# A change to a kernel

A Trainium2 kernel in raw Bass for eight cores. Each change is traced through the code before it is run; then its result is given, and at the end why.

## The inputs

From the reference program:

~~~python
D_MODEL = 2048
BATCH = 8
SEQ = 2048
DEPTH = 1
HEAD_DIM = 64
N_Q_HEADS = D_MODEL // HEAD_DIM
N_KV_HEADS = 4
GQA_GROUP = N_Q_HEADS // N_KV_HEADS
WINDOW = 128
GLA_HEADS = 4
GLA_DK = (D_MODEL // 2) // GLA_HEADS
GLA_DV = D_MODEL // GLA_HEADS
GLA_GATE_RANK = 16
GLA_GATE_NORMALIZER = 16.0
GLA_CHUNK = 64
FFN_HIDDEN = ((8 * D_MODEL // 3 + 255) // 256) * 256
RMS_EPS = 1e-6
MASK_VALUE = -1e30
IN_WIDTHS = (
    N_Q_HEADS * HEAD_DIM,
    N_KV_HEADS * HEAD_DIM,
    N_KV_HEADS * HEAD_DIM,
    GLA_HEADS * GLA_DK,
    GLA_HEADS * GLA_DK,
    GLA_HEADS * GLA_DV,
    GLA_GATE_RANK,
    GLA_HEADS * GLA_DV,
    D_MODEL,
    D_MODEL,
)
D_IN = sum(IN_WIDTHS)
kernel_name = "hybrid_swa_sink_gla_swiglu_block"
def setup_inputs(seed: int = 0) -> dict:
    key = jax.random.key(seed)
    ks = jax.random.split(key, 14)
    f32 = jnp.float32
    def normal(k, shape, scale):
        return jax.random.normal(k, shape, f32) * scale
    return {
        "x": jax.random.normal(ks[0], (BATCH, SEQ, D_MODEL), f32),
        "norm1_w": 1.0 + normal(ks[1], (DEPTH, D_MODEL), 0.02),
        "w_in": normal(ks[2], (DEPTH, D_MODEL, D_IN), D_MODEL ** -0.5),
        "gla_gate_w2": normal(ks[3], (DEPTH, GLA_GATE_RANK, GLA_HEADS * GLA_DK), GLA_GATE_RANK ** -0.5),
        "gla_gate_b": normal(ks[4], (DEPTH, GLA_HEADS * GLA_DK), 0.02),
        "attn_sinks": normal(ks[5], (DEPTH, N_Q_HEADS), 0.5),
        "gla_norm_w": 1.0 + normal(ks[6], (DEPTH, GLA_DV), 0.02),
        "w_out": normal(ks[7], (DEPTH, D_MODEL, D_MODEL), D_MODEL ** -0.5),
        "norm2_w": 1.0 + normal(ks[8], (DEPTH, D_MODEL), 0.02),
        "w_ffn_gate": normal(ks[9], (DEPTH, D_MODEL, FFN_HIDDEN), D_MODEL ** -0.5),
        "w_ffn_up": normal(ks[10], (DEPTH, D_MODEL, FFN_HIDDEN), D_MODEL ** -0.5),
        "w_ffn_down": normal(ks[11], (DEPTH, FFN_HIDDEN, D_MODEL), FFN_HIDDEN ** -0.5),
        "final_norm_w": 1.0 + normal(ks[12], (D_MODEL,), 0.02),
    }
~~~

## The kernel

This version passes the check below. Parts that the changes do not touch are left out, as marked.

~~~python
import numpy as np
import concourse.bass as bass
import concourse.mybir as mybir
from collections import deque
from concourse.bass_utils import run_bass_kernel_spmd
F32 = mybir.dt.float32
BF16 = mybir.dt.bfloat16
AF = mybir.ActivationFunctionType
ALU = mybir.AluOpType
AX = mybir.AxisListType
D = 2048
T = 2048
HT = 1024
NTL = HT // 128
KC = D // 128
FF = 5632
HC = FF // 128
DIN = 12816
O_AQ, O_AK, O_AV, O_GQ, O_GK, O_GV, O_GLR, O_GR, O_GA, O_GB = (
    0, 2048, 2304, 2560, 3584, 4608, 6656, 6672, 8720, 10768)
EPS = 1e-6
NEG = -30000.0
KB = 1024
CELLS = 8
PIECES = (8, 8, 7, 7, 7, 7)
POFF = (0, 8, 16, 23, 30, 37)
LAST = len(PIECES) - 1
FIRST = ([((O_AV, 256), (O_GLR, 16)), KC * 272], [((O_AK, 256),), KC * 256], [((O_AQ, 512),), KC * 512],
         [((O_GA, 512),), KC * 512])
class Signal:
    def __init__(self, nc, name, values, step=1):
        self.sem = nc.alloc_semaphore(name=name)
        self.name = name
        self.step = step
        self.n = 0
        self.values = values.setdefault(name, {})
        self.final = values["final"]
    def up(self, key):
        self.n += self.step
        assert not self.final or self.values[key] == self.n, (self.name, key)
        self.values[key] = self.n
        return self.sem, self.step
    def at(self, key):
        return self.values[key] if self.final else self.values.get(key, self.step)
class Queue:
    def __init__(self, engine):
        self.e = engine
        self.seen = {}
    def wait_ge(self, sig, key):
        v = sig.at(key)
        if self.seen.get(sig.name, 0) < v:
            self.e.wait_ge(sig.sem, v)
            self.seen[sig.name] = v
def sb(nc, name, off, shape, dt):
    n = 1
    for s in shape:
        n *= s
    flat = nc.alloc_sbuf_tensor_at(name, [128, n], dt, offset=off)[:, :]
    if len(shape) == 1:
        return flat
    if len(shape) == 2:
        return flat.rearrange("p (a b) -> p a b", a=shape[0])
    return flat.rearrange("p (a b c) -> p a b c", a=shape[0], b=shape[1])
NBIG, NUP, NDN = 30, HC, 4 * len(PIECES)
NHALF = NBIG + NUP + NDN
NLOADS = 2 * NHALF
def cells_of(i):
    half, n = divmod(i, NHALF)
    ring = 4 - 4 * half
    if n < NBIG:
        c = 2 * ((n + 2 * half) % 4)
        return c, c + 1
    if n < NBIG + NUP:
        return ring + (n - NBIG) % 4,
    return (ring + n - NBIG - NUP) % CELLS,
def turned_by_dma(h, t):
    return h < 3 or t < 4
def banks_of(u):
    return (0, 1, 2, 3) if u % 2 == 0 else (4, 5, 6, 7)
def make_plan():
    plan = []
    put = plan.append
# ... lines 83 to 85 left out
    def bank(pool, *freed):
        lst = pools[pool]
        b = lst[turn[pool] % len(lst)]
        turn[pool] += 1
        return b, hold(b, *freed)
    def hold(b, *freed):
        before, held[b] = held[b], freed
        return before
# ... lines 94 to 96 left out
    def load():
        i = count["load"]
        if i == NLOADS or any(cell_busy[c] for c in cells_of(i)):
            return False
        put(("load", i, sum([cell_freed[c] for c in cells_of(i)], ())))
        for c in cells_of(i):
            cell_busy[c] = True
        count["load"] = i + 1
        return True
    def take():
        i = count["take"]
        count["take"] = i + 1
        return i
    def done_with(i, key):
        free_cells(cells_of(i), key)
    def free_cells(cells, key):
        for c in cells:
            cell_busy[c], cell_freed[c] = False, (key,)
        while load():
            pass
    chain_q, side_q, par = deque(), deque(), []
    def step(q):
        while q:
            try:
                next(q[0])
                return
            except StopIteration:
                q.popleft()
    def step_all():
        for gen in list(par):
            try:
                next(gen)
            except StopIteration:
                par.remove(gen)
    def tick():
        step(chain_q)
        step(side_q)
        step_all()
    def drain_par():
        while par:
            step_all()
    def drain(q):
        while q:
            for _ in q.popleft():
                pass
    def spaced(gen):
        for _ in gen:
            yield
            yield
    def sleep(n):
        for _ in range(n):
            yield
    def turned(norm, half, t, qs):
        for q in qs:
            b, prev = bank("s", ("d_nm", ("x", norm, half, t, q)))
            put(("turn", norm, half, t, q, b, prev))
    def norm1_tile(t):
        put(("n1_sq", 0, t))
        yield
        put(("n1_sc", 0, t))
        yield
        turned(1, 0, t, range(2))
        yield
    def norm1_next():
        yield from sleep(24)
        ready = ()
        for tiles, after in (((0,), (2,)), ((1,), (3,)), ((2,), (4,)), ((3,), (5,)), ((4, 5), (6, 7)), ((6, 7), ())):
            for u in tiles:
                put(("n1_sq", 1, u))
                yield
            for u in ready:
                put(("x_mul", u))
            yield
            for u in tiles:
                put(("n1_sc", 1, u))
                yield
            for u in tiles:
                for q in range(4):
                    put(("x_turn", u, q))
                    yield
            yield from sleep(21 - 6 * len(tiles))
            for u in after:
                put(("x_load", 1, u))
            yield
            yield
            ready = tiles
        for u in ready:
            put(("x_mul", u))
        yield
    def norm2_tile(half, t):
        put(("n2_sc", half, t))
        yield
        turned(2, half, t, (0, 1))
        yield
    def glr_tile(half, t):
        yield
        yield
        b, prev = bank("s", ("a_pj", ("glr", half, t)))
        put(("glr", half, t, b, prev))
        yield
    def w2_split():
        for i in range(5):
            put(("w2", i))
            yield
            if i == 0:
                yield
    def attention(half):
        n = 32
        for i in range(n + 3):
            if 0 <= i - 3:
                put(("at_mask", half, i - 3))
            if 0 <= i - 1 < n:
                put(("at_sum", half, i - 1))
            if i < n:
                prev = sum([hold(b, ("d_at", ("sel", half, i))) for b in (3, 4, 5, 6)], ())
                put(("at_score", half, i, prev))
            yield
            if i < n:
                put(("at_exp", half, i))
            if 0 <= i - 3:
                prev = hold(7, ("d_at", ("out", half, i - 3)))
                put(("at_pv", half, i - 3, prev))
            if 0 <= i - 1 < n:
                put(("at_turn", half, i - 1))
            yield
    gate_bank = ["s"]
    def gates_pre(half, h, tb):
        for dk in range(2):
            key = (half, h, tb, dk)
            b, prev = bank(gate_bank[0], ("a_gt", ("l",) + key))
            put(("gt_mm", half, h, tb, dk, b, prev))
            yield
        put(("gt_log", half, h, tb))
        yield
        put(("gt_sub", half, h, tb))
        for dk in range(2):
            yield
            put(("gt_scan", half, h, tb, dk))
        yield
        put(("gt_mid", half, h, tb))
        yield
    def gates_side(half, h):
        yield from gates_pre(half, h, 0)
        put(("gt_eg", half, h, 0))
        put(("gt_ei", half, h, 0))
        yield
        yield from gates_pre(half, h, 1)
    def chain_pair(half, h, t0):
        def c1(t):
            ba, pa = bank("s", ("d_ch", ("am", half, h, t)))
            bk, pk = (None, None) if turned_by_dma(h, t) else bank("s", ("a_ch", ("kt", half, h, t)))
            put(("c1", half, h, t, ba, pa, bk, pk))
        def c2(t):
            bo, po = bank("s", ("d_ch", ("G", half, h, t)))
            b0, p0 = bank("s", ("d_ch", ("S", half, h, t, 0)))
            b1, p1 = bank("s", ("d_ch", ("S", half, h, t, 1)))
            put(("c2", half, h, t, bo, po, (b0, b1), (p0, p1)))
            if turned_by_dma(h, t):
                put(("G_turn", half, h, t))
        def c3(t):
            b, p = (None, None) if turned_by_dma(h, t) else bank("s", ("d_ch", ("mT", half, h, t)))
            put(("c3", half, h, t, b, p))
# ... lines 259 to 284 left out
        for tb in range(2):
# ... lines 286 to 299 left out
        def settle():
            drain(chain_q)
            gate_bank[0] = "s"
            if h == 0 and half == 0:
                put(("v_prev",))
            if h + 1 < 4:
                side_q.append(gates_side(half, h + 1))
            put(("s_init", half, h))
            put(("k_turn", half, h))
# ... lines 309 to 367 left out
        def classic(sub, tb):
            n = 2 * tb + sub
            bg, pg = bank("m", ("a_ff", ("s", half, n)))
            put(("fg", half, n, sub, tb, ig, bg, pg))
            tick()
            bu, pu = bank("m", ("d_ff", (half, sub, tb)))
            put(("fu", half, n, sub, tb, iu, bu, pu))
            if (sub, tb) == (1, 1):
                done_with(ig, ("p_ff", ("g", half, n)))
                done_with(iu, ("p_ff", ("u", half, n)))
            tick()
# ... lines 379 to 403 left out
        up = u % 2
# ... lines 405 to 410 left out
        def product(m, b, first):
            put(("prod", half, u, m, i, b, done[b] if first else (), first))
            if m % 2:
                tick()
        def w_sum(name):
            if u + 1 < NUP:
                put(("w_sum", half, u + 1, name))
# ... lines 418 to 438 left out
    def final_first(t):
        put(("f_sum", 0, t))
        for g in range(4):
            put(("f_ld", t, g))
            yield
        yield from sleep(2)
        for g in range(4):
            put(("f_sc", t, g))
            yield
            put(("f_st", t, g))
        yield from sleep(3)
    def scale_last():
        for g in range(3):
            put(("t_pre", g))
            yield
    def tail_last(t):
        put(("f_sum", 1, t))
        put(("t_last", t))
        yield
    def tail_tile(t):
        put(("f_sum", 1, t))
        yield
        put(("t_tile", t))
        if t in (0, 1):
            yield
            put(("t_ld", t + 2))
# ... lines 465 to 511 left out
    norm1 = [norm1_tile(t) for t in range(NTL)]
    def norm_step(t, n=1):
        if t < NTL:
            for _ in range(n):
                next(norm1[t])
# ... lines 517 to 521 left out
    for half in range(2):
# ... lines 523 to 525 left out
        iv, ik = take(), take()
        if half == 0:
            norm_step(0)
            norm_step(1)
            for _ in range(3):
                load()
            norm_step(0, 2)
            norm_step(1)
        for t in range(NTL):
            if half == 0:
                norm_step(t + 2)
                norm_step(t + 1)
                norm_step(t + 2)
            b, prev = bank("m", ("a_pj", ("v", half, t)))
            put(("v", half, t, iv, b, prev))
            par.append(glr_tile(half, t))
            tick()
        for tb in range(2):
            for kp in range(2):
                b, prev = bank("m", ("d_k", (1, half, tb, kp)), ("a_pj", ("k", 0, half, tb, kp)))
# ... lines 546 to 554 left out
        for kvh in range(4):
            iq, ig = take(), take()
            for tb in range(2):
# ... lines 558 to 562 left out
                    tick()
                for pr in range(4):
                    b, prev = bank("m", ("a_pj", ("g", half, kvh, tb, pr)))
                    put(("g", half, kvh, tb, pr, ig, b, prev))
                    if pr == 3 and tb == 1:
                        done_with(ig, ("p_pj", ("g", half, kvh, tb, pr)))
                    if (kvh, tb, pr) == (0, 0, 1):
                        chain_q.append(attention(half))
                    tick()
            if kvh == 1:
                gate_bank[0] = "m"
                side_q.append(spaced(gates_side(half, 0)))
        drain(side_q)
# ... lines 576 to 582 left out
def build_program(nc, values):
    def din(name, shape):
        return nc.dram_tensor(name, list(shape), F32, kind="ExternalInput").ap()
# ... lines 586 to 601 left out
    out = nc.dram_tensor("out", [T, D], F32, kind="ExternalOutput").ap()
    hd = nc.dram_tensor("hd", [T, D], F32, kind="Internal").ap()
    w2d = nc.dram_tensor("w2d", [96, 1024], BF16, kind="Internal").ap()
    sd = nc.dram_tensor("sd", [4, 128, 1024], F32, kind="Internal").ap()
# ... lines 606 to 612 left out
    def at(off, shape, dt):
        n = 4 if dt == F32 else 2
        for s in shape:
            n *= s
        assert off + n <= 212736, (off, shape)
        names[0] += 1
        return off, n, names[0], shape, dt
    def alloc(name, off, shape, dt):
        off, _, i, shape, dt = at(off, shape, dt)
        return sb(nc, "%s%d" % (name, i), base + off, shape, dt)
# ... lines 623 to 638 left out
    XO = C0 + 64 * KB
    X = alloc("X", XO, [KC, HT], BF16)
    MT = XO + 32 * KB
    mT = alloc("mT", MT, [KC, HT], BF16)
    M0 = MT + 32 * KB
# ... lines 644 to 646 left out
    kT = [alloc("kT", M0 + o_ * KB, [HT], BF16) for o_ in (44, 46, 36, 38)]
    vT = alloc("vT", M0 + 8 * KB, [NTL, 256], BF16)
    a_sel = alloc("a_sel", M0 + 12 * KB, [8, 128], F32)
    a_P = [alloc("a_P", M0 + o_ * KB, [8, 128], BF16) for o_ in (16, 18, 68)]
    a_q = [alloc("a_q", M0 + o_ * KB, [4, 512], BF16) for o_ in (40, 20)]
    a_sg = [alloc("a_sg", M0 + o_ * KB, [4, 512], BF16) for o_ in (32, 24)]
    a_tmp = [alloc("a_tmp", M0 + o_ * KB, [512], F32) for o_ in (28, 30)]
    a_pc = [alloc("a_pc", M0 + o_ * KB, [8, 128], BF16) for o_ in (0, 70)]
    a_pp = alloc("a_pp", M0 + 2 * KB, [8, 128], BF16)
    a_sm = [alloc("a_sm", M0 + 4 * KB + 256 * j, [2, 8], F32) for j in range(4)]
    a_sd = [alloc("a_sd", M0 + 5 * KB + 256 * j, [5, 8], F32) for j in range(4)]
    nsink = alloc("nsink", M0 + 6 * KB, [32], F32)
    Sst = [alloc("Sst", M0 + 4 * KB * j, [2, 512], F32) for j in range(2)]
    Sbf = [alloc("Sbf", M0 + 8 * KB + 2 * KB * j, [2, 512], BF16) for j in range(2)]
    g_v = [alloc("g_v", M0 + (12 + j) * KB, [512], BF16) for j in range(4)]
    g_rs = [alloc("g_rs", M0 + (16 + j) * KB, [512], BF16) for j in range(4)]
    g_tmp = [alloc("g_tmp", M0 + (20 + 2 * j) * KB, [512], F32) for j in range(2)]
    g_S2 = [alloc("g_S2", M0 + (24 + 2 * j) * KB, [512], F32) for j in range(2)]
# ... lines 665 to 693 left out
    xs = [dict([(n, alloc("xs", C0 + (32 * h + 8 + 8 * j) * KB, [8, 512], BF16)) for j, n in enumerate("ABC")],
               D=xq[0, 1], E=xq[1, 0]) for h in range(2)]
# ... lines 696 to 703 left out
    ps = [nc.alloc_psum_tensor("ps%d" % i, [128, 512], F32) for i in range(3)]
    psS = nc.alloc_psum_tensor("psS", [128, 4, 512], F32)
    ps += [psS[:, i, :] for i in range(4)]
    ps.append(nc.alloc_psum_tensor("ps7", [128, 512], F32))
    sview = psS[:, :, :].rearrange("p b (c k) -> p (b c) k", c=2)
    def turned8(b):
        return ps[b][:, :].bitcast(BF16).rearrange("p (a b) -> p a b", a=8)
    def turned_view(b):
        return ps[b][:, 0:256].bitcast(BF16).rearrange("p (a b) -> p a b", a=4)
    def flat(ap):
        return ap.rearrange("p a b -> p (a b)")
    def col(j):
        return stat[:, j:j + 1]
    def norm_cols(norm, t):
        j = {1: 0, 2: 24, "f": 48, "g": 72}[norm] + 3 * t
        return col(j), col(j + 1), col(j + 2)
    def xbuf(half, t):
        return xn0[t] if half == 0 else xnr[t % 2]
    def hview(half, t, g):
        r0 = half * HT + t * 128
        return hd[r0:r0 + 128, g * 512:(g + 1) * 512]
    def oview(half, t, g):
        r0 = half * HT + t * 128
        return out[r0:r0 + 128, g * 512:(g + 1) * 512]
# ... lines 728 to 733 left out
        for kvh in range(1, 4):
# ... lines 735 to 750 left out
    def weights(i):
        c = cells_of(i)
        return wsl[c[0] // 2] if len(c) == 2 else wcl[c[0]]
    def slot_cols(i, n):
        return weights(i)[:, 0:KC * n].rearrange("p (k c) -> p k c", k=KC)
    def w_quarter(i, r, c):
        return slot_cols(i, 256)[:, 8 * r:8 * r + 8, 128 * c:128 * c + 128]
    def w_extra(half, u, name):
        return wx[half][(3 * u + "ADE".index(name)) % 4]
    def ff_load(half, u):
        return half * NHALF + NBIG + u
    def sig(name, step=1):
        return Signal(nc, name, values, step)
    def dsig(name):
        return Signal(nc, name, values, 16)
    p_tr, p_pj, p_at, p_ch, p_wo, p_ff, p_dn = [sig(s) for s in (
        "p_tr", "p_pj", "p_at", "p_ch", "p_wo", "p_ff", "p_dn")]
    a_nm, a_pj, a_at, a_gt, a_gl, a_ch, a_wo, a_ff, a_dn, a_fin = [sig(s) for s in (
        "a_nm", "a_pj", "a_at", "a_gt", "a_gl", "a_ch", "a_wo", "a_ff", "a_dn", "a_fin")]
    d_c, d_nm, d_k, d_at, d_w2, d_gt, d_gl, d_ch, d_wo, d_ff, d_dn, d_fin, d_xs, d_ws = [sig(s) for s in (
        "d_c", "d_nm", "d_k", "d_at", "d_w2", "d_gt", "d_gl", "d_ch", "d_wo", "d_ff", "d_dn", "d_fin", "d_xs", "d_ws")]
    g_rs_, g_sp, g_sg, g_at, g_mi, g_gb, g_ch, g_ff, g_fin = [sig(s) for s in (
        "g_rs", "g_sp", "g_sg", "g_at", "g_mi", "g_gb", "g_ch", "g_ff", "g_fin")]
    l_c = [dsig("l_c%d" % i) for i in range(6)]
    l_x = [dsig("l_x%d" % i) for i in range(8)]
    l_xr = [dsig("l_xr%d" % i) for i in range(2)]
    l_w = [dsig("l_w%d" % i) for i in range(CELLS)]
    l_f = [dsig("l_f%d" % i) for i in range(4)]
    s_f = [dsig("s_f%d" % i) for i in range(4)]
    l_w2r, s_w2, l_w2, l_gn, l_fn = [dsig(s) for s in ("l_g2r", "s_g2", "l_g2", "l_gn", "l_fn")]
    x_at = [dsig("x_at%d" % i) for i in range(2)]
    x_kt = [dsig("x_kt%d" % i) for i in range(2)]
    x_G = [dsig("x_G%d" % i) for i in range(2)]
    x_n = [dsig("x_n%d" % i) for i in range(2)]
    l_S = [dsig("l_S%d" % i) for i in range(2)]
    s_S = [dsig("s_S%d" % i) for i in range(2)]
    l_h = [dsig("l_h%d" % i) for i in range(8)]
# ... lines 788 to 794 left out
    def tensor_program(pe):
        on = Queue(pe)
        def bank_free(prev):
            for s, key in prev:
                on.wait_ge(signals[s], key)
        def loaded(i):
            on.wait_ge(l_w[cells_of(i)[0]], (i, len(loads[i]) - 1))
        def group(o, lhs, rhs, n=KC):
            for k in range(n):
                ins = pe.matmul(o, lhsT=lhs(k), rhs=rhs(k), start=k == 0, stop=k == n - 1)
            return ins
        def turned4(tv, src, n=4):
            for j in range(n):
                ins = pe.transpose(out=tv[:, j, :], in_=src(j), identity=identb)
            return ins
        def feat(i, c0, tb, b, n=512):
            w = slot_cols(i, n)
            return group(ps[b][:, :], lambda k: w[:, k, c0:c0 + 128], lambda k: X[:, k, tb * 512:(tb + 1) * 512])
        def tok(i, n, t, b):
            w = slot_cols(i, n)
            return group(ps[b][:, 0:n], lambda k: X[:, k, t * 128:(t + 1) * 128], lambda k: w[:, k, 0:n])
        def x_block(norm, half, tb):
            for t in range(tb * 4, tb * 4 + 4):
                on.wait_ge(d_nm, ("x", norm, half, t, 1))
        for kind, *st in plan:
# ... lines 820 to 833 left out
            elif kind == "glr":
                half, t, b, prev = st
                on.wait_ge(g_sp, (half, t, 4))
                bank_free(prev)
                pe.transpose(out=turned_view(b)[0:96, 0, :], in_=gst[t % 4], identity=identb).then_inc(
                    *p_tr.up(("glr", half, t)))
            elif kind == "k":
# ... lines 841 to 845 left out
            elif kind in ("q", "g"):
                half, kvh, tb, pr, i, b, prev = st
                loaded(i)
                bank_free(prev)
                feat(i, pr * 128, tb, b).then_inc(*p_pj.up((kind, half, kvh, tb, pr)))
            elif kind == "at_score":
                half, i, prev = st
# ... lines 853 to 860 left out
                for pr in range(4):
                    for hf in range(2):
                        hs = slice(hf * 64, hf * 64 + 64)
                        o = ps[3 + hf * 2 + pr // 2]
                        c0 = (pr % 2) * 256
                        q = a_q[tb][hs, pr, n * 128:(n + 1) * 128]
                        if gb > 0:
                            ins = pe.matmul(o[:, c0:c0 + 256], lhsT=q, rhs=kT[kvh][hs, (gb - 1) * 128:(gb + 1) * 128],
                                            start=True, stop=True)
                        else:
                            if half == 1:
                                pe.matmul(o[:, c0:c0 + 128], lhsT=q, rhs=kprev[hs, kvh, :], start=True, stop=True)
                            ins = pe.matmul(o[:, c0 + 128:c0 + 256], lhsT=q, rhs=kT[kvh][hs, 0:128], start=True,
                                            stop=True)
                ins.then_inc(*p_at.up(("score", half, i)))
            elif kind == "at_pv":
                half, i, prev = st
                kvh, tb, n = i // 8, i // 4 % 2, i % 4
                gb = tb * 4 + n
                on.wait_ge(d_at, ("mask", half, i))
                bank_free(prev)
                blocks = []
                if gb > 0:
                    blocks.append((vT[:, gb - 1, kvh * 64:(kvh + 1) * 64], a_pp))
                elif half == 1:
                    on.wait_ge(g_mi, "v_prev")
                    blocks.append((vprev[:, kvh, :], a_pp))
                blocks.append((vT[:, gb, kvh * 64:(kvh + 1) * 64], a_pc[i % 2]))
                for j, (v, p) in enumerate(blocks):
                    for hf in range(2):
                        ins = pe.matmul(ps[7][hf * 64:hf * 64 + 64, :], lhsT=v, rhs=p[:, hf * 4:hf * 4 + 4, :],
                                        start=j == 0, stop=j == len(blocks) - 1)
                ins.then_inc(*p_at.up(("pv", half, i)))
            elif kind == "gt_mm":
                half, h, tb, dk, b, prev = st
# ... lines 896 to 901 left out
                pe.matmul(ps[b][:, :], lhsT=w2S[0:96, h * 256 + dk * 128:h * 256 + (dk + 1) * 128],
                          rhs=glrS[0:96, tb * 512:(tb + 1) * 512], start=True, stop=True).then_inc(
                    *p_ch.up(("gt", half, h, tb, dk)))
            elif kind in ("gq", "gk"):
# ... lines 906 to 1008 left out
    def scalar_program(act):
        on = Queue(act)
        on.wait_ge(d_c, "pconst")
        act.activation(out=ssb[:, 0:1], in_=pconst[:, 0:1], func=AF.Square).then_inc(*a_nm.up("table"))
        for kind, *st in plan:
# ... lines 1014 to 1043 left out
            elif kind == "q":
                half, kvh, tb, pr, i, b, prev = st
                on.wait_ge(p_pj, ("q", half, kvh, tb, pr))
                act.copy(out=a_q[tb][:, pr, :], in_=ps[b][:, :]).then_inc(*a_pj.up(("q", half, kvh, tb, pr)))
            elif kind == "g":
                half, kvh, tb, pr, i, b, prev = st
                on.wait_ge(p_pj, ("g", half, kvh, tb, pr))
                if (kvh, tb, pr) >= (0, 0, 2):
                    before = (half, kvh, tb, pr - 2) if pr >= 2 else (half, kvh - (tb == 0), 1 - tb, pr + 2)
                    on.wait_ge(g_sg, before)
                act.activation(out=a_tmp[pr % 2], in_=ps[b][:, :], func=AF.Tanh, scale=0.5).then_inc(
                    *a_pj.up(("g", half, kvh, tb, pr)))
            elif kind == "at_score":
                half, i, prev = st
                on.wait_ge(p_at, ("score", half, i))
                if i > 0:
                    on.wait_ge(a_at, ("P", half, i - 1))
                if half == 0 and i % 8 == 0:
                    ins = act.activation(out=a_sel, in_=sview[:, :, 128:256], func=AF.Copy, scale=0.0, bias=NEG)
                else:
                    ins = act.activation(out=a_sel, in_=sview[:, :, 0:128], func=AF.Copy)
                ins.then_inc(*a_at.up(("sel", half, i)))
            elif kind == "at_exp":
                half, i = st
                on.wait_ge(d_at, ("neg", half, i))
                if i >= 3:
                    on.wait_ge(x_at[(i - 3) % 2], (half, i - 3))
                for h in range(8):
                    ins = act.activation(out=a_P[i % 3][:, h, :], in_=a_sel[:, h, :], func=AF.Exp, scale=0.125,
                                         bias=a_sm[i % 4][:, 1, h:h + 1])
                ins.then_inc(*a_at.up(("P", half, i)))
                on.wait_ge(d_at, ("sd", half, i))
                act.activation(out=a_sd[i % 4][:, 1, :], in_=a_sd[i % 4][:, 0, :], func=AF.Exp).then_inc(
                    *a_at.up(("sd", half, i)))
            elif kind == "gt_mm":
                half, h, tb, dk, b, prev = st
                on.wait_ge(d_gt, ("m", half, h, tb, dk))
                if (h, tb) > (0, 0):
                    on.wait_ge(d_gt, ("mid", half) + ((h, 0) if tb else (h - 1, 1)))
                    on.wait_ge(a_gt, ("c", half) + ((h, 0) if tb else (h - 1, 1)))
                act.activation(out=gl[:, dk, :], in_=ps[b][:, :], func=AF.Abs,
                               bias=gbias[:, h * 2 + dk:h * 2 + dk + 1]).then_inc(*a_gt.up(("l", half, h, tb, dk)))
            elif kind == "gt_log":
                half, h, tb = st
                on.wait_ge(a_gt, ("l", half, h, tb, 1))
                act.activation(out=flat(gl), in_=flat(gl), func=AF.Exp, scale=-1.0).then_inc(
                    *a_gt.up(("e", half, h, tb)))
                on.wait_ge(a_gt, ("e", half, h, tb))
                act.activation(out=flat(gl), in_=flat(gl), func=AF.Ln, bias=1.0).then_inc(
                    *a_gt.up(("n", half, h, tb)))
            elif kind == "gt_eg":
                half, h, tb = st
                on.wait_ge(d_gt, ("mid", half, h, tb))
                if (h, tb) > (0, 0):
                    on.wait_ge(d_gl, ("q", half) + ((h, 0) if tb else (h - 1, 1)) + (1,))
                act.activation(out=flat(eg), in_=flat(gm), func=AF.Exp, scale=1.0 / 16).then_inc(
                    *a_gt.up(("g", half, h, tb)))
            elif kind == "gt_ei":
                half, h, tb = st
                if (h, tb) > (0, 0):
                    on.wait_ge(d_gl, ("k", half) + ((h, 0) if tb else (h - 1, 1)) + (1,))
                act.activation(out=flat(ei), in_=flat(gm), func=AF.Exp, scale=-1.0 / 16).then_inc(
                    *a_gt.up(("i", half, h, tb)))
                if h >= 2:
# ... lines 1108 to 1228 left out
    def vector_program(dve):
        on = Queue(dve)
        tt, stt, ts = dve.tensor_tensor, dve.scalar_tensor_tensor, dve.tensor_scalar
        def out_rows(half, hc):
            if half == 1 and hc >= 36:
                for j in range(4):
                    on.wait_ge(s_f[j], NTL - 1)
        for kind, *st in plan:
            if kind == "init":
                dve.memset(pconst, -0.5).then_inc(*d_c.up("pconst"))
                on.wait_ge(l_c[1], 0)
                for j, dst in enumerate((identb, tri, trip, triq)):
                    ins = dve.tensor_copy(out=dst, in_=cst_tmp[:, j, :])
                ins.then_inc(*d_c.up("cst"))
            elif kind == "n1_sc":
                half, t = st
                on.wait_ge(g_rs_, (1, half, t))
# ... lines 1246 to 1254 left out
            elif kind == "turn":
                norm, half, t, q, b, prev = st
                on.wait_ge(p_tr, (norm, half, t, q))
                on.wait_ge(l_c[0 if norm == 1 else 2], 0)
                w = nw[:, norm - 1, q * 8:(q + 1) * 8].unsqueeze(2).to_broadcast([128, 8, 128])
                tt(out=X[:, q * 8:(q + 1) * 8, t * 128:(t + 1) * 128], in0=turned8(b), in1=w,
# ... lines 1261 to 1300 left out
            elif kind == "at_score":
# ... lines 1302 to 1305 left out
                mq = triq.bitcast(mybir.dt.uint16).unsqueeze(1).to_broadcast([128, 8, 128])
                dve.copy_predicated(a_sel, mq, sview[:, :, 128:256]).then_inc(*d_at.up(("sel", half, i)))
                on.wait_ge(d_at, ("sel", half, i))
                dve.tensor_reduce(out=sm[:, 0, :], in_=a_sel, axis=AX.X, op=ALU.max).then_inc(
                    *d_at.up(("max", half, i)))
                on.wait_ge(d_k, ("sink", half))
                on.wait_ge(d_at, ("max", half, i))
                stt(out=sm[:, 1, :], in0=sm[:, 0, :], scalar=-0.125, in1=nsink[:, kvh * 8:(kvh + 1) * 8], op0=ALU.mult,
                    op1=ALU.min).then_inc(*d_at.up(("neg", half, i)))
                on.wait_ge(d_at, ("neg", half, i))
                if i >= 4:
                    on.wait_ge(g_at, (half, i - 4))
                tt(out=sd_[:, 0, :], in0=sink[:, kvh * 8:(kvh + 1) * 8], in1=sm[:, 1, :], op=ALU.add).then_inc(
                    *d_at.up(("sd", half, i)))
            elif kind == "at_sum":
                half, i = st
                sd_ = a_sd[i % 4]
                on.wait_ge(a_at, ("sd", half, i))
                dve.tensor_reduce(out=sd_[:, 2, :], in_=a_P[i % 3], axis=AX.X, op=ALU.add).then_inc(
                    *d_at.up(("u1", half, i)))
                on.wait_ge(d_at, ("u1", half, i))
                tt(out=sd_[:, 3, :], in0=sd_[:, 2, :], in1=sd_[:, 1, :], op=ALU.add).then_inc(
                    *d_at.up(("u2", half, i)))
                on.wait_ge(d_at, ("u2", half, i))
                dve.reciprocal(out=sd_[:, 4, :], in_=sd_[:, 3, :]).then_inc(*d_at.up(("sum", half, i)))
            elif kind == "at_mask":
                half, i = st
                gb = i // 4 % 2 * 4 + i % 4
                pc = a_pc[i % 2]
                on.wait_ge(x_at[i % 2], (half, i))
                if half * NTL + gb > 0:
                    if i > 0:
                        on.wait_ge(p_at, ("pv", half, i - 1))
                    tt(out=a_pp, in0=pc, in1=trip.unsqueeze(1).to_broadcast([128, 8, 128]), op=ALU.mult).then_inc(
                        *d_at.up(("prev", half, i)))
                    on.wait_ge(d_at, ("prev", half, i))
                tt(out=pc, in0=pc, in1=tri.unsqueeze(1).to_broadcast([128, 8, 128]), op=ALU.mult).then_inc(
                    *d_at.up(("mask", half, i)))
            elif kind == "at_pv":
                half, i, prev = st
                kvh, tb, n = i // 8, i // 4 % 2, i % 4
                t_ = (tb * 4 + n) * 128
                on.wait_ge(p_at, ("pv", half, i))
                on.wait_ge(g_sg, (half, kvh, tb, 3))
                tt(out=mT[:, kvh * 4:(kvh + 1) * 4, t_:t_ + 128], in0=ps[7][:, :].rearrange("p (a b) -> p a b", a=4),
                   in1=a_sg[tb][:, :, n * 128:(n + 1) * 128], op=ALU.mult).then_inc(*d_at.up(("out", half, i)))
            elif kind == "gt_mm":
                half, h, tb, dk, b, prev = st
                on.wait_ge(p_ch, ("gt", half, h, tb, dk))
                on.wait_ge(l_c[4], 0)
                if (h, tb) > (0, 0):
                    on.wait_ge(a_gt, ("c", half) + ((h, 0) if tb else (h - 1, 1)))
                ts(out=gm[:, dk, :], in0=ps[b][:, :], scalar1=gbias[:, h * 2 + dk:h * 2 + dk + 1], scalar2=0.0,
                   op0=ALU.add, op1=ALU.min).then_inc(*d_gt.up(("m", half, h, tb, dk)))
            elif kind == "gt_sub":
                half, h, tb = st
                on.wait_ge(a_gt, ("n", half, h, tb))
                on.wait_ge(d_gt, ("m", half, h, tb, 1))
                tt(out=flat(gm), in0=flat(gm), in1=flat(gl), op=ALU.subtract).then_inc(*d_gt.up(("s", half, h, tb)))
            elif kind == "gt_scan":
                half, h, tb, dk = st
                on.wait_ge(g_mi, ("scan", half))
                on.wait_ge(d_gt, ("s", half, h, tb))
                dve.tensor_tensor_scan(out=gl[:, dk, :], data0=scanm, data1=gm[:, dk, :], initial=0.0, op0=ALU.mult,
                                       op1=ALU.add).then_inc(*d_gt.up(("c", half, h, tb, dk)))
            elif kind == "gt_mid":
                half, h, tb = st
                on.wait_ge(d_gt, ("c", half, h, tb, 1))
                v = flat(gl).rearrange("p (a b) -> p a b", a=8)
                tt(out=flat(gm).rearrange("p (a b) -> p a b", a=8), in0=v,
                   in1=v[:, :, 63:64].to_broadcast([128, 8, 128]), op=ALU.subtract).then_inc(
                    *d_gt.up(("mid", half, h, tb)))
            elif kind == "gq":
                half, h, tb, dk, i, b, prev = st
                on.wait_ge(p_pj, ("gq", half, h, tb, dk))
                on.wait_ge(a_gt, ("g", half, h, tb))
                stt(out=qd[:, dk, tb * 512:(tb + 1) * 512], in0=ps[b][:, :], scalar=1.0 / 16, in1=eg[:, dk, :],
                    op0=ALU.mult, op1=ALU.mult).then_inc(*d_gl.up(("q", half, h, tb, dk)))
# ... lines 1384 to 1407 left out
            elif kind == "c2":
                half, h, t, bo, po, bu, pu = st
                on.wait_ge(a_gt, ("c", half, h, t // 4))
                for dk in range(2):
                    S = Sst[h % 2][:, dk, :]
# ... lines 1413 to 1422 left out
            elif kind == "c3":
                half, h, t, b, prev = st
                mv = mT[:, h * 4:(h + 1) * 4, t * 128:(t + 1) * 128]
                if not turned_by_dma(h, t):
                    on.wait_ge(p_ch, ("G", half, h, t))
                    G = turned_view(b)
                else:
                    on.wait_ge(x_G[t % 2], (half, h, t))
                    G = g_GT[t % 2]
# ... lines 1432 to 1573 left out
    def gpsimd_program(pool):
        on = Queue(pool)
        tt, ts, copy = pool.tensor_tensor, pool.tensor_scalar, pool.tensor_copy
        def rstd(cols, n, f, key):
            ss, mean, r = cols
            ts(out=mean, in0=ss, scalar1=f / n, scalar2=f * EPS, op0=ALU.mult, op1=ALU.add).then_inc(
                *g_rs_.up(("mean",) + key))
            on.wait_ge(d_c, "pconst")
            on.wait_ge(g_rs_, ("mean",) + key)
            tt(out=r, in0=mean, in1=pconst[:, 0:1], op=ALU.pow).then_inc(*g_rs_.up(key))
        for kind, *st in plan:
# ... lines 1585 to 1668 left out
            elif kind == "at_sum":
                half, i = st
                P = a_P[i % 3]
# ... lines 1672 to 1727 left out
    def sync_program(sp):
        on = Queue(sp)
        for kind, *st in plan:
            if kind == "init":
                sp.dma_start(out=nw[:, 0, :], in_=n1).then_inc(*l_c[0].up(0))
                sp.dma_start(out=cst_tmp, in_=cst).then_inc(*l_c[1].up(0))
                sp.dma_start(out=nw[:, 1, :], in_=n2).then_inc(*l_c[2].up(0))
                sp.dma_start(out=sink, in_=sink_l).then_inc(*l_c[3].up(0))
                sp.dma_start(out=gbias, in_=gb_d).then_inc(*l_c[4].up(0))
                sp.dma_start(out=w2m, in_=w2m_d).then_inc(*l_c[5].up(0))
            elif kind == "w2_load":
                on.wait_ge(s_w2, 0)
                on.wait_ge(x_n[0], (NTL - 2, 3))
                sp.dma_start(out=w2S[0:96, :], in_=w2d).then_inc(*l_w2.up("w2"))
            elif kind == "gnw":
                half, = st
                if half == 1:
                    on.wait_ge(a_dn, (0, 31))
                sp.dma_start(out=gnws, in_=gnw).then_inc(*l_gn.up(half))
            elif kind == "w2":
                i, = st
                if i == 0:
                    sp.dma_start(out=wt[0][0:96, :], in_=w2r).then_inc(*l_w2r.up(0))
                elif i == 4:
                    on.wait_ge(d_w2, "w2")
                    sp.dma_start(out=w2d, in_=w2S[0:96, :]).then_inc(*s_w2.up(0))
            elif kind == "at_turn":
                half, i = st
                on.wait_ge(g_at, (half, i))
                if i >= 2:
                    on.wait_ge(p_at, ("pv", half, i - 2))
                sp.dma_start_transpose(out=a_pc[i % 2], in_=flat(a_P[i % 3])).then_inc(*x_at[i % 2].up((half, i)))
            elif kind == "x_turn":
                t, q = st
                on.wait_ge(d_nm, ("sc", 1, 1, t))
                sp.dma_start_transpose(out=X[:, q * 4:(q + 1) * 4, t * 128:(t + 1) * 128],
                                       in_=xnr[t % 2][:, q * 512:(q + 1) * 512]).then_inc(*x_n[t % 2].up((t, q)))
            elif kind == "k_turn":
                half, h = st
                on.wait_ge(d_at, ("out", half, 31))
                for tb in range(2 if turned_by_dma(h, NTL - 1) else 1):
                    on.wait_ge(d_gl, ("k", half, h, tb, 1))
                    if h > 0:
                        on.wait_ge(p_ch, ("u", half, h - 1, tb * 4 + 3, 1))
                    for dk in range(2):
                        sp.dma_start_transpose(out=g_kt[tb][:, :, dk * 128:(dk + 1) * 128],
                                               in_=ki[:, dk, tb * 512:(tb + 1) * 512]).then_inc(
                            *x_kt[tb].up((half, h, dk)))
            elif kind == "G_turn":
# ... lines 1777 to 1780 left out
                elif h > 0:
                    on.wait_ge(d_ch, ("mT", half, h - 1, t + 6))
                sp.dma_start_transpose(out=g_GT[t % 2], in_=g_G[t % 2]).then_inc(*x_G[t % 2].up((half, h, t)))
            elif kind == "s_init":
                half, h = st
# ... lines 1786 to 1893 left out
def build_nc():
    values = {"final": False}
    build_program(bass.Bass("TRN2", target_bir_lowering=False), values)
    values["final"] = True
    nc = bass.Bass("TRN2", target_bir_lowering=False)
    build_program(nc, values)
    return nc
def _consts():
    j = np.arange(128)[:, None]
    i = np.arange(128)[None, :]
    cst = np.zeros((128, 4, 128), np.float32)
    cst[:, 0, :] = np.eye(128, dtype=np.float32)
    cst[:, 1, :] = np.where(j <= i, 1.0, 0.0)
    cst[:, 2, :] = np.where(j > i, 1.0, 0.0)
    cst[:, 3, :] = np.where(i <= j, 1.0, 0.0)
    return cst
def _w2m():
    m = np.zeros((128, 4), np.float32)
    for blk, piece in enumerate((0, 1, 2, 0, 1, 0)):
        m[blk * 16:(blk + 1) * 16, piece] = 1.0
    return m
def _col_layout(v):
    return np.ascontiguousarray(np.asarray(v, np.float32).reshape(KC, 128).T)
def _run(w, cols):
    b = np.concatenate([w[:, c:c + n] for c, n in cols], axis=1).reshape(KC, 128, -1)
    return np.ascontiguousarray(b.transpose(1, 0, 2).reshape(128, -1))
def make_in_maps(inputs, ncores=8):
# ... lines 1921 to 1926 left out
    shared = {
# ... lines 1928 to 1938 left out
        "w2r": np.ascontiguousarray(np.tile(f(inputs["gla_gate_w2"])[0], (6, 1))),
# ... lines 1940 to 1949 left out
def kernel(**inputs):
    nc = build_nc()
    in_maps = make_in_maps(inputs, 8)
    res = run_bass_kernel_spmd(nc, in_maps, core_ids=list(range(8)))
    return np.stack([np.asarray(r["out"], dtype=np.float32) for r in res.results], axis=0)
~~~

## The check

Each version is built for the chip and then run in the instruction-level simulator with its race detector on. The run must end, and the outputs must be finite and agree with the reference within bounds. A version can fail by a data race, a semaphore race, a deadlock, NaN or inf, wrong values, a read of memory that it has not written, or a refusal by the build. The simulator fills memory that was never written with NaN and refuses most reads of bytes that still belong to an earlier tile.

## Change 1, to the kernel above

~~~diff
--- before.py
+++ after.py
@@ -155,8 +155,9 @@
         yield
         put(("n1_sc", 0, t))
         yield
-        turned(1, 0, t, range(2))
-        yield
+        for q in range(2):
+            turned(1, 0, t, (q,))
+            yield
     def norm1_next():
         yield from sleep(24)
         ready = ()
@@ -202,9 +203,9 @@
                 yield
     def attention(half):
         n = 32
-        for i in range(n + 3):
-            if 0 <= i - 3:
-                put(("at_mask", half, i - 3))
+        for i in range(n + 4):
+            if 0 <= i - 4:
+                put(("at_mask", half, i - 4))
             if 0 <= i - 1 < n:
                 put(("at_sum", half, i - 1))
             if i < n:
@@ -213,9 +214,9 @@
             yield
             if i < n:
                 put(("at_exp", half, i))
-            if 0 <= i - 3:
-                prev = hold(7, ("d_at", ("out", half, i - 3)))
-                put(("at_pv", half, i - 3, prev))
+            if 0 <= i - 4:
+                prev = hold(7, ("d_at", ("out", half, i - 4)))
+                put(("at_pv", half, i - 4, prev))
             if 0 <= i - 1 < n:
                 put(("at_turn", half, i - 1))
             yield
@@ -223,7 +224,7 @@
     def gates_pre(half, h, tb):
         for dk in range(2):
             key = (half, h, tb, dk)
-            b, prev = bank(gate_bank[0], ("a_gt", ("l",) + key))
+            b, prev = bank(gate_bank[0], ("d_gt", ("m",) + key))
             put(("gt_mm", half, h, tb, dk, b, prev))
             yield
         put(("gt_log", half, h, tb))
@@ -529,13 +530,14 @@
             norm_step(1)
             for _ in range(3):
                 load()
-            norm_step(0, 2)
+            norm_step(0, 3)
             norm_step(1)
         for t in range(NTL):
             if half == 0:
                 norm_step(t + 2)
                 norm_step(t + 1)
                 norm_step(t + 2)
+                norm_step(t + 1)
             b, prev = bank("m", ("a_pj", ("v", half, t)))
             put(("v", half, t, iv, b, prev))
             par.append(glr_tile(half, t))
@@ -566,7 +568,7 @@
                     put(("g", half, kvh, tb, pr, ig, b, prev))
                     if pr == 3 and tb == 1:
                         done_with(ig, ("p_pj", ("g", half, kvh, tb, pr)))
-                    if (kvh, tb, pr) == (0, 0, 1):
+                    if (kvh, tb, pr) == (0, 0, 0):
                         chain_q.append(attention(half))
                     tick()
             if kvh == 1:
@@ -651,11 +653,11 @@
     a_q = [alloc("a_q", M0 + o_ * KB, [4, 512], BF16) for o_ in (40, 20)]
     a_sg = [alloc("a_sg", M0 + o_ * KB, [4, 512], BF16) for o_ in (32, 24)]
     a_tmp = [alloc("a_tmp", M0 + o_ * KB, [512], F32) for o_ in (28, 30)]
-    a_pc = [alloc("a_pc", M0 + o_ * KB, [8, 128], BF16) for o_ in (0, 70)]
+    a_pc = [alloc("a_pc", M0 + o_ * KB, [8, 128], BF16) for o_ in (0, 70, 6)]
     a_pp = alloc("a_pp", M0 + 2 * KB, [8, 128], BF16)
-    a_sm = [alloc("a_sm", M0 + 4 * KB + 256 * j, [2, 8], F32) for j in range(4)]
-    a_sd = [alloc("a_sd", M0 + 5 * KB + 256 * j, [5, 8], F32) for j in range(4)]
-    nsink = alloc("nsink", M0 + 6 * KB, [32], F32)
+    a_sm = [alloc("a_sm", M0 + 4 * KB + 64 * j, [2, 8], F32) for j in range(4)]
+    a_sd = [alloc("a_sd", M0 + 4 * KB + 256 + 192 * j, [5, 8], F32) for j in range(4)]
+    nsink = alloc("nsink", M0 + 5 * KB, [32], F32)
     Sst = [alloc("Sst", M0 + 4 * KB * j, [2, 512], F32) for j in range(2)]
     Sbf = [alloc("Sbf", M0 + 8 * KB + 2 * KB * j, [2, 512], BF16) for j in range(2)]
     g_v = [alloc("g_v", M0 + (12 + j) * KB, [512], BF16) for j in range(4)]
@@ -778,7 +780,7 @@
     l_f = [dsig("l_f%d" % i) for i in range(4)]
     s_f = [dsig("s_f%d" % i) for i in range(4)]
     l_w2r, s_w2, l_w2, l_gn, l_fn = [dsig(s) for s in ("l_g2r", "s_g2", "l_g2", "l_gn", "l_fn")]
-    x_at = [dsig("x_at%d" % i) for i in range(2)]
+    x_at = [dsig("x_at%d" % i) for i in range(3)]
     x_kt = [dsig("x_kt%d" % i) for i in range(2)]
     x_G = [dsig("x_G%d" % i) for i in range(2)]
     x_n = [dsig("x_n%d" % i) for i in range(2)]
@@ -865,8 +867,10 @@
                         c0 = (pr % 2) * 256
                         q = a_q[tb][hs, pr, n * 128:(n + 1) * 128]
                         if gb > 0:
-                            ins = pe.matmul(o[:, c0:c0 + 256], lhsT=q, rhs=kT[kvh][hs, (gb - 1) * 128:(gb + 1) * 128],
-                                            start=True, stop=True)
+                            for r in (0, 64):
+                                k0 = (gb - 1) * 128 + r
+                                ins = pe.matmul(o[r:r + 64, c0 + r:c0 + r + 192], lhsT=q[:, r:r + 64],
+                                                rhs=kT[kvh][hs, k0:k0 + 192], start=True, stop=True)
                         else:
                             if half == 1:
                                 pe.matmul(o[:, c0:c0 + 128], lhsT=q, rhs=kprev[hs, kvh, :], start=True, stop=True)
@@ -885,7 +889,7 @@
                 elif half == 1:
                     on.wait_ge(g_mi, "v_prev")
                     blocks.append((vprev[:, kvh, :], a_pp))
-                blocks.append((vT[:, gb, kvh * 64:(kvh + 1) * 64], a_pc[i % 2]))
+                blocks.append((vT[:, gb, kvh * 64:(kvh + 1) * 64], a_pc[i % 3]))
                 for j, (v, p) in enumerate(blocks):
                     for hf in range(2):
                         ins = pe.matmul(ps[7][hf * 64:hf * 64 + 64, :], lhsT=v, rhs=p[:, hf * 4:hf * 4 + 4, :],
@@ -1067,7 +1071,7 @@
                 half, i = st
                 on.wait_ge(d_at, ("neg", half, i))
                 if i >= 3:
-                    on.wait_ge(x_at[(i - 3) % 2], (half, i - 3))
+                    on.wait_ge(x_at[i % 3], (half, i - 3))
                 for h in range(8):
                     ins = act.activation(out=a_P[i % 3][:, h, :], in_=a_sel[:, h, :], func=AF.Exp, scale=0.125,
                                          bias=a_sm[i % 4][:, 1, h:h + 1])
@@ -1077,7 +1081,8 @@
                     *a_at.up(("sd", half, i)))
             elif kind == "gt_mm":
                 half, h, tb, dk, b, prev = st
-                on.wait_ge(d_gt, ("m", half, h, tb, dk))
+                on.wait_ge(p_ch, ("gt", half, h, tb, dk))
+                on.wait_ge(l_c[4], 0)
                 if (h, tb) > (0, 0):
                     on.wait_ge(d_gt, ("mid", half) + ((h, 0) if tb else (h - 1, 1)))
                     on.wait_ge(a_gt, ("c", half) + ((h, 0) if tb else (h - 1, 1)))
@@ -1236,6 +1241,7 @@
         for kind, *st in plan:
             if kind == "init":
                 dve.memset(pconst, -0.5).then_inc(*d_c.up("pconst"))
+                dve.memset(psS[:, :, :], 0.0)
                 on.wait_ge(l_c[1], 0)
                 for j, dst in enumerate((identb, tri, trip, triq)):
                     ins = dve.tensor_copy(out=dst, in_=cst_tmp[:, j, :])
@@ -1331,8 +1337,8 @@
             elif kind == "at_mask":
                 half, i = st
                 gb = i // 4 % 2 * 4 + i % 4
-                pc = a_pc[i % 2]
-                on.wait_ge(x_at[i % 2], (half, i))
+                pc = a_pc[i % 3]
+                on.wait_ge(x_at[i % 3], (half, i))
                 if half * NTL + gb > 0:
                     if i > 0:
                         on.wait_ge(p_at, ("pv", half, i - 1))
@@ -1351,10 +1357,7 @@
                    in1=a_sg[tb][:, :, n * 128:(n + 1) * 128], op=ALU.mult).then_inc(*d_at.up(("out", half, i)))
             elif kind == "gt_mm":
                 half, h, tb, dk, b, prev = st
-                on.wait_ge(p_ch, ("gt", half, h, tb, dk))
-                on.wait_ge(l_c[4], 0)
-                if (h, tb) > (0, 0):
-                    on.wait_ge(a_gt, ("c", half) + ((h, 0) if tb else (h - 1, 1)))
+                on.wait_ge(a_gt, ("l", half, h, tb, dk))
                 ts(out=gm[:, dk, :], in0=ps[b][:, :], scalar1=gbias[:, h * 2 + dk:h * 2 + dk + 1], scalar2=0.0,
                    op0=ALU.add, op1=ALU.min).then_inc(*d_gt.up(("m", half, h, tb, dk)))
             elif kind == "gt_sub":
@@ -1754,9 +1757,9 @@
             elif kind == "at_turn":
                 half, i = st
                 on.wait_ge(g_at, (half, i))
-                if i >= 2:
-                    on.wait_ge(p_at, ("pv", half, i - 2))
-                sp.dma_start_transpose(out=a_pc[i % 2], in_=flat(a_P[i % 3])).then_inc(*x_at[i % 2].up((half, i)))
+                if i >= 3:
+                    on.wait_ge(p_at, ("pv", half, i - 3))
+                sp.dma_start_transpose(out=a_pc[i % 3], in_=flat(a_P[i % 3])).then_inc(*x_at[i % 3].up((half, i)))
             elif kind == "x_turn":
                 t, q = st
                 on.wait_ge(d_nm, ("sc", 1, 1, t))
~~~

### Trace

1. The diff in order.
 - `norm1_tile`: two `turned` calls with a yield each. Pool "s" banks, X columns.
 - `attention`: mask and pv lag 4 trips, not 3; 36 trips. Bank 7.
 - `gates_pre`: the bank is freed by `d_gt` "m", not `a_gt` "l".
 - Main loop: `norm_step(0, 3)`, an extra `norm_step(t + 1)`, attention queued at g (0,0,0).
 - Allocations: third `a_pc` at M0+6 KiB; `a_sm`, `a_sd` and `nsink` packed.
 - `x_at` becomes three semaphores.
 - PE scores: two matmuls, 64 queries by 192 keys each. Banks 3..6.
 - pv, exp, mask and turn: indices mod 3.
 - `gt_mm`: ACT reads the bank first, then DVE.
 - DVE init: a memset of `psS`.

2. Norm generator. New yields: sq, sc, turn q0, turn q1, so four. Tile 0 gets `norm_step(0)` plus 3, which is 4. Tile 1 gets sq and sc before the loop, then q0 and q1 at t=0. In trip t, tile t+2 gets sq and sc, tile t+1 gets q0 and q1. At t=6 tile 7 is finished; at t=7 both guards skip. No tile has a fifth `next`, so no StopIteration. Is tile t turned before the v of t? Tile 0 is turned before the loop and tile t+1 in trip t, before v t+1. `x_block` waits on q=1, the later of the two on DVE. Closed.

3. Packing. `a_sm` is 64 bytes, four end at 4 KiB+256. `a_sd` is 160 bytes at stride 192, four end at 4 KiB+256+768 = 5 KiB. `nsink` takes 128 bytes at 5 KiB. `a_pc[2]` is 2048 bytes, 6..8 KiB, and `vT` starts at 8 KiB. No overlap among printed attention buffers. `Sst[1]` covers 4..8 KiB, but for heads 1 and 3; SP's earlier `k_turn` waits `("out", half, 31)`, which covers SP's own `s_init`, and `settle` drains attention before `s_init` in the plan; the Pool's waits are left out. Whether an omitted allocation lives at 6..8 KiB cannot be seen.

4. Ring of three. Turn i waits `("pv", half, i - 3)`, the previous reader of `a_pc[i % 3]`. pv i-3 follows mask i-3, whose wait is `x_at[i % 3]` at i-3; so the increment for i cannot meet that wait. `at_exp` i waits `x_at[i % 3]` for i-3, the same index since (i-3)%3 = i%3, before rewriting `a_P[i % 3]`. Values are 16, 32, and so on per semaphore, one DMA in flight on each. Closed for races.

5. Does the lag of 4 hang? Trip i on DVE: mask i-4, sum i-1, score i, then out i-4. On PE: score i, pv i-4. On SP: turn i-1, waiting pv i-4, put just earlier in the same trip. Trip 4: mask 0 waits turn 0 (trip 1). Trip 3: turn 2 has no pv wait; trip 4: turn 3 waits pv 0. Mask i waits pv i-1, put one trip earlier. Last trip 35: mask 31 and pv 31. Each of these waits points at an earlier plan entry.

6. Timing against projections. Taking eight ticks per tb (the q loop is partly left out), kvh 0 has q at ticks 0..3 and g at 4..7. Attention's first step is now tick 4, score i at tick 4+2i, out i at tick 4+2(i+4)+1 = 13+2i. Score 4 is at tick 12, after q of tb 1 at 8..11. Score 8 is at 20, after q at 16..19. The `a_q[0]` overwrite at 16 follows score 3 at tick 10, and PE completes in order, so `p_pj` covers the reads. Is out 3 put before the next writer of `a_sg[0]`? Out 3 is at tick 19, g of kvh 1 is put at 20; out 7 at 27 precedes the g at 28. With the old start the lag would have brought out 3 to tick 20, after that put; the earlier start removes this. The Pool's own wait is left out.

7. Split scores. For r=0, queries 0..63 write columns c0..c0+191; for r=64, queries 64..127 write c0+64..c0+255, with keys ending at (gb+1)*128, inside `kT`. Operand shapes: K=64, M=64, N=192, output starting at partition 0 or 64, legal column tiles. The two `hf` row tiles use banks 3,4 and 5,6, so never one bank; the Trainium skill's PSUM page lets different column tiles share a bank. `start=True` clears bits per bank and quadrant, not data, and nothing accumulates. `ins` ends as the last matmul issued, and matmuls complete in order.

8. Unwritten corners. Rows 64..127, columns 0..63 of the previous block are read by ACT's Copy; rows 0..63, columns 64..127 of the current block are an input of `copy_predicated`. Could they reach the result? `triq` is true where key <= query. Rows 64..127 with keys 0..63 are all true, so `a_sel` takes the current score over the stale one. Rows 0..63 with keys 64..127 are all false, so the stale value is not taken. The window needs exactly previous keys > query and current keys <= query: all are computed. For gb=0 in half 0 only the current block is read, written in full; in half 1 both are written.

9. Are the corners ever-written memory? The memset covers all 4 banks by 512 fp32, a 4-byte write that is legal on DVE. Later stale contents are finite matmul results or pairs of finite bf16, and are discarded.

10. Is the memset ordered? It carries no semaphore, but the `cst` increment follows on the same strict-FIFO DVE queue. The PE's first printed users, the norm transposes, need `identb`, so must follow `cst`; its wait is in omitted lines. ACT's score read follows `p_at`, hence PE, hence `cst`. DVE's neighbours touch `pconst` and constants only.

11. Gates. ACT: waits `p_ch`, `l_c[4]`, and for later blocks "mid" and "c", then writes `gl` and raises "l". DVE waits "l" and then reads the bank, so the dropped waits on `p_ch`, `l_c[4]` and "c" hold transitively. The bank is freed by "m", now the last reader. `gt_sub` still waits "n" and "m" of dk 1. Chain PE, ACT, DVE in one entry: no cycle, and the two readers no longer meet on the bank. Does `signals` hold "d_gt"? Its construction is left out; a missing name would fail the build.

12. Forecast. No fault follows from the printed lines. The riskiest new access is ACT's and DVE's read of corners that the split scores leave unwritten; it closes with `dve.memset(psS[:, :, :], 0.0)` and the `triq` selection. What remains open includes an omitted neighbour at 6..8 KiB, the Pool's waits and whether `signals` holds "d_gt". The version is expected to pass.

Verdict before the run: it passes the check (chance of passing: 77 in 100).

### Result

The version passed the check. It also gave the right result on a Trainium2 chip.

## Why change 1 passed

A near version failed with a data race:

~~~text
PsumBankConflict: PSUM bank conflict (core 0): DVE READ(ps0) and the earlier Activation READ(ps0) both use PSUM bank 0, partitions 0-31, and nothing orders them: the earlier instruction is Activation instruction #216 and engine DVE is only synchronized with Activation instructions through #215.
Prior Instruction I-19582 : ACT Activation out=[dt.float32@gl91_133_set:[[1024, 128], [1, 512]]] in=[dt.float32@ps0_set:[[512, 128], [1, 512]], dt.float32@gbias5_47_set:[[8, 128], [1, 1]], 1, 0] func=ActivationFunctionType.Abs  update:S[a_gt]++1
[cut]
~~~

From that version to this one:

~~~diff
--- before.py
+++ after.py
@@ -225,5 +225,5 @@
         for dk in range(2):
             key = (half, h, tb, dk)
-            b, prev = bank(gate_bank[0], ("a_gt", ("l",) + key), ("d_gt", ("m",) + key))
+            b, prev = bank(gate_bank[0], ("d_gt", ("m",) + key))
             put(("gt_mm", half, h, tb, dk, b, prev))
             yield
@@ -1358,8 +1358,5 @@
             elif kind == "gt_mm":
                 half, h, tb, dk, b, prev = st
-                on.wait_ge(p_ch, ("gt", half, h, tb, dk))
-                on.wait_ge(l_c[4], 0)
-                if (h, tb) > (0, 0):
-                    on.wait_ge(a_gt, ("c", half) + ((h, 0) if tb else (h - 1, 1)))
+                on.wait_ge(a_gt, ("l", half, h, tb, dk))
                 ts(out=gm[:, dk, :], in0=ps[b][:, :], scalar1=gbias[:, h * 2 + dk:h * 2 + dk + 1], scalar2=0.0,
                    op0=ALU.add, op1=ALU.min).then_inc(*d_gt.up(("m", half, h, tb, dk)))
~~~

The place that the near version broke is the gate bank, which has two readers on different engines: ACT's `act.activation(out=gl[:, dk, :], in_=ps[b][:, :], func=AF.Abs` and DVE's `ts(out=gm[:, dk, :], in0=ps[b][:, :]`. The Trainium skill's PSUM page counts read against read on one bank and quadrant as a collision, so each reader must be ordered against the other, not only against the matmul.

In the kernel before the change, ACT waited for DVE with `on.wait_ge(d_gt, ("m", half, h, tb, dk))`. The change drops that wait, so the order must come from the other side. DVE's new `on.wait_ge(a_gt, ("l", half, h, tb, dk))` supplies it, and the bank is then released by the last reader, `("d_gt", ("m",) + key)`.

The near version had ACT start on `p_ch` but left DVE on `p_ch` too. Its message names exactly this pair: ACT's Abs read of `ps0` into `gl`, and a DVE read of `ps0` with DVE synchronized only through Activation #215, one short of #216. Releasing the bank on both keys protected the next writer there, not the two readers from each other.

DVE's removed waits on `p_ch`, `l_c[4]` and `"c"` are all made by ACT before it raises "l".

The trace in hindsight. The forecast was right. Step 11 decided it: DVE waits "l" before reading the bank, so "the two readers no longer meet on the bank"; the near version's message confirms that danger. The closing step ranked the unwritten score corners as riskiest, a different place from the one the near version broke.

The words "no longer" in step 11 are loose: in the kernel before the change, ACT's wait on "m" already kept the two readers apart.

The run settles the doubts left open: an omitted allocation at 6 to 8 KiB, the Pool's waits, and whether `signals` holds "d_gt". Steps 3, 6, 10 and 11 rested partly on left-out lines: other allocations, the q loop and Pool's wait, the PE transposes' waits, and the `signals` table. The chip run also gave the right result.

To carry over. When a change reverses or removes a wait between two engines that both read one PSUM bank and quadrant, check that the later reader now waits on the earlier reader's completion, not only on the matmul, and that the bank is released after the last reader.
